# Two gated feed-forward layers around a state-space and latent-attention mixer

A Trainium2 kernel in Tile, and a series of changes to it. Each change is traced through the code, then its result is given.

`ffn` walks the pairs of 128 hidden columns, first with plain products and then with the seven-product scheme of `wino`; operands are split into float32r high and low parts, and each product takes three matmuls per slice of 128 contracted rows. `mix` projects the normalised input, runs a state-space branch through the DRAM tables dB, dP, dM, dO and dK, and runs a latent-attention branch beside it. `ssm_setup`, `ssm_back` and `recurrence` are generators: `behind` advances a generator by a paced credit and orders each new instruction after the last earlier one on its engine. SBUF tiles share the tags s6 (20 slots), w4 (15) and t2 (6), and the eight PSUM banks are split as gu 4, dn 2 and bg 2, with `self.free` letting `gu` and `dn` borrow from bg. Semaphores follow from the recorded reads and writes of each tile, and the manual dependencies add ordering only.

## The inputs

The reference program's inputs, by name, type and shape:

~~~text
x_prompt: float32 [1, 512, 1024]
x_sample: float32 [1, 256, 1024]
g_ffn1_pre: float32 [1, 1024]
w_ffn1_gate: float32 [1, 1024, 2816]
w_ffn1_up: float32 [1, 1024, 2816]
w_ffn1_down: float32 [1, 2816, 1024]
g_ffn1_post: float32 [1, 1024]
g_mix_pre: float32 [1, 1024]
w_in: float32 [1, 1024, 1184]
lam_re_fwd: float32 [1, 32, 64]
lam_im_fwd: float32 [1, 32, 64]
log_dt_fwd: float32 [1, 32]
b_re_fwd: float32 [1, 32, 64, 16]
b_im_fwd: float32 [1, 32, 64, 16]
c_re_fwd: float32 [1, 32, 16, 64]
c_im_fwd: float32 [1, 32, 16, 64]
lam_re_bwd: float32 [1, 32, 64]
lam_im_bwd: float32 [1, 32, 64]
log_dt_bwd: float32 [1, 32]
b_re_bwd: float32 [1, 32, 64, 16]
b_im_bwd: float32 [1, 32, 64, 16]
c_re_bwd: float32 [1, 32, 16, 64]
c_im_bwd: float32 [1, 32, 16, 64]
d_skip: float32 [1, 512]
w_glu: float32 [1, 512, 512]
b_glu: float32 [1, 512]
g_ssm_out: float32 [1, 512]
g_q: float32 [1, 384]
w_uq: float32 [1, 384, 768]
g_kv: float32 [1, 256]
w_ukv: float32 [1, 256, 1024]
g_att_out: float32 [1, 512]
w_out: float32 [1, 1024, 1024]
g_mix_post: float32 [1, 1024]
g_ffn2_pre: float32 [1, 1024]
w_ffn2_gate: float32 [1, 1024, 2816]
w_ffn2_up: float32 [1, 1024, 2816]
w_ffn2_down: float32 [1, 2816, 1024]
g_ffn2_post: float32 [1, 1024]
~~~

## The kernel

This version passes the check below. Parts that the changes do not touch are left out, as marked.

~~~python
from itertools import chain
from contextlib import ExitStack, contextmanager, nullcontext
import numpy as np
import concourse.bass as bass
import concourse.tile as tile
from concourse import mybir
F32 = mybir.dt.float32
F32R = mybir.dt.float32r
AF = mybir.ActivationFunctionType
ALU = mybir.AluOpType
AX = mybir.AxisListType
PSUM = bass.MemoryType.PSUM
D = 1024
DFF = 2816
NT = 768
NJ = 8
EPS = 1e-6
NTILE = NT // 128
NPAIR = DFF // 256
HALF = NT // 2
RUNS = [(64 * j, 64 * j + 64, 0, j) for j in range(NJ)] + [(512 + 32 * j, 544 + 32 * j, 1, j) for j in range(NJ)]
SEQ = (slice(0, 512), slice(512, 768))
def half(i):
    return slice(HALF * i, HALF * i + HALF)
PACE = (2.0, 0.3)
KPACE = 1.1
BACK = 27
WOUT = (35, 36, 37, 38)
AHEAD = 3
ENGINES = {str(getattr(mybir.EngineType, n)) for n in ("PE", "DVE", "Activation", "Pool")}
class Kernel:
    N6, N4, N2 = 20, 15, 6
    def __init__(self, tc, A, outs):
        self.tc, self.nc, self.A, self.outs = tc, tc.nc, A, outs
        self.credit, self.latest = 0, {}
        self.turns, self.free = [0, 0], False
    def s6(self, name, shape, dtype=F32):
        return self.pool.tile([128, *shape], dtype, tag="s6", name=name, bufs=self.N6)
    def w4(self, name, shape, dtype=F32R):
        return self.pool.tile([128, *shape], dtype, tag="w4", name=name, bufs=self.N4)
    def t2(self, name, shape, dtype=F32):
        return self.pool.tile([128, *shape], dtype, tag="t2", name=name, bufs=self.N2)
    def load(self, src, shape, name="raw", tile=None):
        t = (tile or self.w4)(name, shape, F32)
        self.loaded = self.nc.sync.dma_start(t, src)
        return t
    def late(self, dst, src):
        order = mybir.DependencyInfo(mybir.DependencyClass.NoSync, mybir.DependencyReason.DATA)
        i = self.nc.sync.dma_start(dst, src)
        self.tc.add_manual_dep(i.ins, self.loaded.ins.name, order, reason="late")
    def big(self, name, shape):
        return self.pool.tile([128, *shape], F32, tag="a24", name=name, bufs=1)
    def bank(self, tag, shape, name):
        return self.ps.tile(shape, F32, tag=tag, name=name, bufs={"gu": 4, "dn": 2, "bg": 2}[tag])
    def gu(self, shape, name="ps"):
        self.turns[0] += 1
        return self.bank("bg" if self.free and self.turns[0] % 5 == 0 else "gu", shape, name)
    def dn(self, shape, name="ps"):
        self.turns[1] += 1
        return self.bank("bg" if self.free and self.turns[1] % 3 == 0 else "dn", shape, name)
    def bg(self, shape, name="ps"):
        return self.bank("bg", shape, name)
    def split(self, hi, lo, src, eng=None):
        self.nc.scalar.copy(hi, src)
        (eng or self.nc.vector).tensor_tensor(lo, src, hi.bitcast(F32), op=ALU.subtract)
    def opnd(self, src, eng=None):
        t = self.w4("w", [2, 4, 128])
        self.split(t[:, 0], t[:, 1], src, eng)
        return t[:, 0], t[:, 1]
    def wrow(self, src):
        h, l = (self.w4("w", [1024]) for _ in range(2))
        self.split(h, l, src)
        return h, l
    def prod(self, ps, A, B, start, stop):
        for k in range(4):
            first = start and k == 0
            self.nc.tensor.matmul(ps, A[0][:, k, :], B[0][:, k, :], start=first, stop=False, skip_group_check=True)
            self.nc.tensor.matmul(ps, A[0][:, k, :], B[1][:, k, :], start=False, stop=False, skip_group_check=True)
            self.nc.tensor.matmul(ps, A[1][:, k, :], B[0][:, k, :], start=False, stop=stop and k == 3, skip_group_check=True)
    def chain(self, ps, pairs):
        for i, (lh, ll, rh, rl) in enumerate(pairs):
            last = i == len(pairs) - 1
            self.nc.tensor.matmul(ps, lh, rh, start=i == 0, stop=False)
            self.nc.tensor.matmul(ps, lh, rl, start=False, stop=False)
            self.nc.tensor.matmul(ps, ll, rh, start=False, stop=last)
    def runs(self, x, t, drams):
        which, n, j0 = (0, 2, 2 * t) if t < 4 else (1, 4, 4 * t - 16)
        rows, k = drams[which][0].rearrange("(k j) d -> j k d", j=NJ), 128 // n
        return [(rows[j0 + i], x[k * i : k * i + k]) for i in range(n)]
    def load_x(self, x, t, drams):
        for src, dst in self.runs(x, t, drams):
            self.nc.sync.dma_start(dst, src)
    def store_x(self, drams, x, t, ch):
        for dst, src in self.runs(x, t, drams):
            self.nc.sync.dma_start(dst[:, ch], src)
    def bcast(self, t, name):
        self.nc.sync.dma_start(t, self.A[name][0, :].partition_broadcast(128))
        return t
    def rms_factor(self, ss, n):
        nc = self.nc
        r = self.small.tile([128, 1], F32, tag="r", name="r", bufs=4)
# ... lines 102 to 106 left out
    def sumsq(self, src, junk):
        ss = self.small.tile([128, 1], F32, tag="ss", name="ss", bufs=4)
        self.nc.scalar.activation(junk, src, AF.Square, accum_out=ss)
        return ss
    def rms_cols(self, S, n, name):
        nc = self.nc
        ps = self.dn([128, 8], "ps_r")
        for t in range(NTILE):
            nc.tensor.matmul(ps[:, t : t + 1], S[:, 128 * t : 128 * t + 128], self.ones, start=True, stop=True)
        r = self.small.tile([128, NTILE], F32, name=name)
        nc.vector.tensor_scalar(r, ps[:, :NTILE], 1.0 / n, EPS, op0=ALU.mult, op1=ALU.add)
        nc.gpsimd.tensor_tensor(r, r, self.mhalf.broadcast_to([128, NTILE]), op=ALU.pow)
        return r
    def normed(self, xn, x, g, spare):
        r = self.rms_factor([self.sumsq(x, spare)], D)
        self.nc.vector.scalar_tensor_tensor(xn, x, r, g, op0=ALU.mult, op1=ALU.mult)
# ... lines 123 to 131 left out
        def done():
            for kh, ps in enumerate(banks):
                hi, lo = bl["B"][kh, nh]
                self.split(hi[:, :, c], lo[:, :, c], ps)
# ... lines 136 to 184 left out
    def in_order(self):
# ... lines 186 to 189 left out
        for i in traced[n:]:
            e = str(i.engine)
            if e in ENGINES:
                if self.latest.get(e):
                    self.tc.add_manual_dep(i, self.latest[e], order, reason="in order")
                self.latest[e] = i.name
    def combos(self, bl, out):
        def whole(kh, nh, eng):
            f = self.s6(f"F{kh}{nh}", [4, HALF])
            hi, lo = bl["B"][kh, nh]
            eng.tensor_tensor(f, hi.bitcast(F32), lo.bitcast(F32), op=ALU.add)
            return f
        def parts(name, src, eng):
            out[name] = h, l = tuple(self.s6(name + z, [4, HALF], F32R) for z in "hl")
            self.nc.scalar.copy(h, src)
            eng.tensor_tensor(l, src, h.bitcast(F32), op=ALU.subtract)
        dve, pool = self.nc.vector, self.nc.gpsimd
        b11 = whole(0, 0, dve)
        b22 = whole(1, 1, pool)
        yield
        b12 = whole(0, 1, dve)
        yield
        dve.tensor_tensor(b11, b12, b11, op=ALU.subtract)
        b21 = whole(1, 0, pool)
        yield
        dve.tensor_tensor(b12, b22, b12, op=ALU.subtract)
        yield
        dve.tensor_tensor(b22, b22, b11, op=ALU.subtract)
        pool.tensor_tensor(b21, b22, b21, op=ALU.subtract)
        yield
        parts("T2", b22, dve)
        yield
        parts("T1", b11, dve)
        yield
        parts("T3", b12, dve)
        parts("T4", b21, pool)
        yield
    def group(self, last, calls):
        for n, call in enumerate(calls):
            i = call()
            if n == 0 and last is not None:
                order = mybir.DependencyInfo(mybir.DependencyClass.NoSync, mybir.DependencyReason.DATA)
                self.tc.add_manual_dep(i.ins, last.ins.name, order, reason="one group at a time in a bank")
        return i
    def behind(self, steps, count=1):
        traced = self.nc.cur_bb.bb.instructions
        n = len(traced)
        last = {}
        for i in traced[max(0, n - 400) :]:
            last[str(i.engine)] = i.name
        self.credit += count
        while self.credit >= 1:
            self.credit -= 1
            next(steps, None)
        order = mybir.DependencyInfo(mybir.DependencyClass.NoSync, mybir.DependencyReason.DATA)
        for i in traced[n:]:
            if str(i.engine) in last:
                self.tc.add_manual_dep(i, last[str(i.engine)], order, reason="background")
    def ffn(self, bl, wnames, way_out, n_plain, feed, lead, background=iter(()), read=lambda nh: None):
# ... lines 249 to 252 left out
        B = bl["B"]
# ... lines 254 to 256 left out
        def load_m(m, q, tile=None):
            raws[m, q] = [self.load(wv[m][kh][:, :, 256 * q : 256 * q + 256], [4, 256], tile=tile) for kh in range(2)]
        def load_d(q):
            for f in (2 * q, 2 * q + 1):
                raws["d", f] = self.load(wd[128 * f : 128 * f + 128, :], [D])
        def cut(raw, i):
            return raw[:, :, 128 * i : 128 * i + 128]
        def gate_done(hs, i, nh, ps):
            nc.scalar.activation(hs[:, i, half(nh)], ps, AF.Silu)
        def up_done(hs, q, i, nh, ps):
            s = hs[:, i, half(nh)]
            tt(s, s, ps, op=ALU.mult)
            if (2 * q + i) not in hid:
                hid[2 * q + i] = self.s6("hid", [2, NT], F32R)
            h = hid[2 * q + i]
            self.split(h[:, 0, half(nh)], h[:, 1, half(nh)], s)
        def plain(q):
            ops = {}
            def get(m, i):
                ops[m, i] = [self.opnd(cut(raws[m, q][kh], i), start if m == "g" and q == 0 else None) for kh in range(2)]
# ... lines 277 to 303 left out
        def wino(m, q, T, hs, U):
            k1, k2 = raws.pop((m, q))
            a11, a21, a12, a22 = cut(k1, 0), cut(k1, 1), cut(k2, 0), cut(k2, 1)
            U2, U3 = U[:, 0], U[:, 1]
            gate = m == "g"
            s1 = self.t2("s1", [4, 128])
            o11 = self.opnd(a11)
            tt(s1, a21, a22, op=ALU.add)
            tt(a21, a11, a21, op=ALU.subtract)
            tt(a11, s1, a11, op=ALU.subtract)
            pa = self.bank("gu", [128, HALF], "pa")
            self.prod(pa, o11, B[0, 0], True, True)
            nc.scalar.copy(U2, pa)
            pb = self.bank("gu", [128, HALF], "pb")
            self.prod(pb, self.opnd(a11), T["T2"], True, True)
            tt(U2, U2, pb, op=ALU.add)
            pe = self.bank("bg", [128, HALF], "pe")
            self.prod(pe, self.opnd(s1), T["T1"], True, True)
            o12 = self.opnd(a12)
            tt(a12, a12, a11, op=ALU.subtract)
            self.prod(pa, o12, B[1, 0], False, True)
            gate_done(hs, 0, 0, pa) if gate else up_done(hs, q, 0, 0, pa)
            pc = self.bank("gu", [128, HALF], "pc")
            self.prod(pc, self.opnd(a21), T["T3"], True, True)
            tt(U3, U2, pc, op=ALU.add)
            pd = self.bank("gu", [128, HALF], "pd")
            self.prod(pd, self.opnd(a22), T["T4"], True, True)
            if gate:
                c22 = hs[:, 1, half(1)]
                tt(c22, U3, pe, op=ALU.add)
                gate_done(hs, 1, 1, c22)
                c21 = hs[:, 1, half(0)]
                tt(c21, U3, pd, op=ALU.subtract)
                gate_done(hs, 1, 0, c21)
            else:
                tt(pc, U3, pe, op=ALU.add)
                up_done(hs, q, 1, 1, pc)
                tt(pd, U3, pd, op=ALU.subtract)
                up_done(hs, q, 1, 0, pd)
            self.prod(pe, self.opnd(a12), B[1, 1], False, True)
            if gate:
                c12 = hs[:, 0, half(1)]
                tt(c12, U2, pe, op=ALU.add)
                gate_done(hs, 0, 1, c12)
            else:
                tt(pe, U2, pe, op=ALU.add)
                up_done(hs, q, 0, 1, pe)
        def row_of(qs):
            fs = [f for q in qs for f in (2 * q, 2 * q + 1)]
            ws = [self.wrow(raws.pop(("d", f))) for f in fs]
            first = "acc" not in state
            if first:
                state["acc"] = self.big("acc", [NTILE, D])
            acc = state["acc"]
            def product(t, dh, bank):
                c, sl = slice(128 * t, 128 * t + 128), slice(512 * dh, 512 * dh + 512)
                ps = bank([128, 512], "ps_d")
                self.chain(ps, [(hid[f][:, 0, c], hid[f][:, 1, c], w[0][:, sl], w[1][:, sl]) for f, w in zip(fs, ws)])
                def done():
                    if first:
                        nc.scalar.copy(acc[:, t, sl], ps)
                    else:
                        tt(acc[:, t, sl], acc[:, t, sl], ps, op=ALU.add)
                return done
            return acc, product
        def down(q, side=background):
            product = row_of([q])[1]
            for t in range(NTILE):
                for dh in range(2):
                    product(t, dh, self.dn)()
                    if side is background:
                        self.behind(side, PACE[1])
                if side is not background:
                    next(side, None)
        read(0)
        load_m("g", 0)
        T, Q = {}, NPAIR - 1
        for q in range(NPAIR):
            if q and q != n_plain:
                load_d(q - 1)
            if q < n_plain:
                plain(q)
                load_m("g", q + 1)
                load_m("u", q + 1)
                if q:
                    down(q - 1)
                if q == n_plain - 1:
                    self.free = True
                    side = self.combos(bl, T)
                    load_d(q)
                    down(q, side)
                    for _ in side:
                        pass
                continue
            hs = self.s6("hs", [2, NT])
            U = self.s6("U", [2, 2, HALF])
            wino("g", q, T, hs, U[:, 0])
            if q < Q:
                load_m("g", q + 1)
                if q != n_plain:
                    down(q - 1)
            else:
                load_d(q)
            wino("u", q, T, hs, U[:, 1])
            if q < Q:
                load_m("u", q + 1)
        for _ in background:
            pass
        acc, product = row_of([Q - 1, Q])
        return way_out(acc, lambda t, dh: product(t, dh, lambda *a: self.bank("gu", *a)))
    def exp(self, new, x):
        nc = self.nc
        y, c = new("e_y"), new("e_c")
        nc.gpsimd.tensor_tensor(y, self.euler.broadcast_to([128, 32]), x, op=ALU.pow)
        e32 = float(np.float32(np.e))
        nc.vector.tensor_scalar(c, x, -(float(np.log(np.float64(e32))) - 1.0), 1.0, op0=ALU.mult, op1=ALU.add)
        nc.vector.tensor_tensor(y, y, c, op=ALU.mult)
        return y
    def cmul(self, t, o, a, b, eng):
        eng.tensor_tensor(t, a[1], b[1], op=ALU.mult)
        eng.tensor_tensor(o[0], a[0], b[0], op=ALU.mult)
        eng.tensor_tensor(o[0], o[0], t, op=ALU.subtract)
        eng.tensor_tensor(t, a[0], b[1], op=ALU.mult)
        eng.tensor_tensor(o[1], a[1], b[0], op=ALU.mult)
        eng.tensor_tensor(o[1], o[1], t, op=ALU.add)
    def ssm_setup(self):
        nc, A = self.nc, self.A
        dirs = (("fwd", slice(0, 64)), ("bwd", slice(64, 128)))
        dma = nc.sync.dma_start
        tt, ts, stt = nc.vector.tensor_tensor, nc.vector.tensor_scalar, nc.vector.scalar_tensor_tensor
        sm = self.s6("ssm_s", [48, 32])
        used = [0]
        def new(_, k=1):
            used[0] += k
            v = sm[:, used[0] - k : used[0], :]
            return v[:, 0, :] if k == 1 else v
        tA, tC = self.s6("ssm_a", [1536]), self.s6("ssm_c", [1088])
        Bm = tA[:, :1024].rearrange("p (g r c) -> p g r c", r=2, g=32)
        QW = [z.rearrange("p (g r i) -> p g r i", g=32, r=2) for z in (tA[:, 1024:], self.t2("ssm_q", [512]))]
        PW = tC[:, :576].rearrange("p (r m g) -> p r m g", r=2, g=32)
        q = [tC[:, 576 + 256 * x : 832 + 256 * x].rearrange("p (i g) -> p i g", i=8) for x in range(2)]
        nat = self.t2("lam_nat", [2, 128])
        ldt = new("ldt")
        for d, s in dirs:
            for ri, p in enumerate(("re", "im")):
                dma(nat[:32, ri, s], A[f"lam_{p}_{d}"][0])
                dma(Bm[s, :, ri, :], A[f"b_{p}_{d}"][0].rearrange("g p c -> p g c"))
            dma(ldt[s, :], A[f"log_dt_{d}"][0, :].partition_broadcast(64))
        for _ in range(4):
            yield
        ps = self.bg([128, 2, 32], "ps_lam")
        for ri in range(2):
            nc.tensor.transpose(ps[:, ri, :], nat[:32, ri, :], self.ident[:32, :32])
        lre, lim = new("lre"), new("lim")
        nc.vector.tensor_copy(lre, ps[:, 0, :])
# ... lines 459 to 465 left out
        E = self.exp(new, ar)
# ... lines 467 to 516 left out
        yield
        for h, order in ((slice(0, 64), slice(None, None, -1)), (slice(64, 128), slice(None))):
            for r in range(2):
                for x, sign in ((0, 1.0), (1, 2.0 * r - 1)):
                    ts(QW[x][h, :, r, :].rearrange("p g i -> p i g"), q[x][h, order, :], sign, None, op0=ALU.mult)
        yield
        tB, tD = self.s6("ssm_b", [2, 528]), self.s6("ssm_d", [1152])
        fx = new("fx", 4).rearrange("p (x r) g -> p x g r", x=2)
        for r in range(2):
            ts(fx[:, 0, :, r], fr, 1.0, None, op0=ALU.mult)
            ts(fx[:, 1, :, r], fi, 2.0 * r - 1, None, op0=ALU.mult)
        fB, fT = (z.rearrange("p r (g c) -> p g r c", c=16) for z in (tB[:, :, :512], tD[:, :1024].rearrange("p (r x) -> p r x", r=2)))
        spread = [fx[:, x, :, :, None].broadcast_to([128, 32, 2, 16]) for x in range(2)]
        nc.vector.memset(tB[:, :, 512:], 0.0)
        tt(fB, Bm, spread[0], op=ALU.mult)
        tt(fT[:, :, ::-1, :], Bm, spread[1], op=ALU.mult)
        tt(fB, fB, fT, op=ALU.add)
        dma(self.dB, tB)
        yield
        tD = self.s6("ssm_d", [1152])
        PX = [tD[:, 576 * x : 576 * x + 576].rearrange("p (g r i) -> p g r i", g=32, r=2) for x in range(2)]
        for x in range(2):
            for r in range(2):
                sign = -1.0 if x and r else 1.0
                ts(PX[x][0:64, :, r, :].rearrange("p g i -> p i g"), PW[0:64, x], sign, None, op0=ALU.mult)
                ts(PX[x][64:128, :, r, :].rearrange("p g i -> p i g"), PW[64:128, x, ::-1, :], sign, None, op0=ALU.mult)
            yield
        dma(self.dP, tD)
        W = {}
        for b in range(17):
            if b < 16:
                W[b] = self.t2("ssm_w", [512])
                self.product(W[b], self.t2("ssm_t", [512]), Bm, QW, 2 * b, 8)
                yield
            if b:
                ps, w = self.bg([128, 4, 128], "ps_m"), W.pop(b - 1)
                for x in range(4):
                    nc.tensor.transpose(ps[:, x, :], w[:, 128 * x : 128 * x + 128], self.ident)
                stg = self.t2("ssm_stg", [4, 128])
                nc.scalar.copy(stg, ps)
                dma(self.dM[:, 2 * b - 2 : 2 * b].rearrange("p g r n -> p (g r) n"), stg)
                yield
    def product(self, out, tmp, a, b, g0, n):
        tt = self.nc.vector.tensor_tensor
        wide = [128, 4, n, 16]
        a = a[:, g0 : g0 + 2].rearrange("p g r c -> p (g r) c")[:, :, None, :].broadcast_to(wide)
        b0, b1 = (z[:, g0 : g0 + 2].rearrange("p g r i -> p (g r) i")[:, :, :, None].broadcast_to(wide) for z in b)
        to = lambda z: z.rearrange("p (x i c) -> p x i c", x=4, c=16)
        tt(to(out), a, b0, op=ALU.mult)
        tt(tmp.rearrange("p (g r n) -> p g r n", g=2, r=2)[:, :, ::-1, :], a, b1, op=ALU.mult)
        tt(out, out, tmp, op=ALU.add)
    def ssm_back(self):
        nc, A = self.nc, self.A
        dma = nc.sync.dma_start
        tt, stt = nc.vector.tensor_tensor, nc.vector.scalar_tensor_tensor
        tB, tD = self.s6("ssm_b", [1024]), self.s6("ssm_d", [1152])
        CT = tB.rearrange("p (g r c) -> p g r c", r=2, g=32)
        PX = [tD[:, 576 * x : 576 * x + 576].rearrange("p (g r i) -> p g r i", g=32, r=2) for x in range(2)]
        dma(tD, self.dP)
        craw = self.s6("craw", [2, 4, 128])
        for ri, p in enumerate(("re", "im")):
            for d, s in (("fwd", slice(0, 64)), ("bwd", slice(64, 128))):
                dma(craw[:, ri, :, s], A[f"c_{p}_{d}"][0].rearrange("(b g) c p -> (g c) b p", b=4))
        dsk = self.small.tile([64, 16], F32, name="dsk")
        nc.gpsimd.memset(dsk, 0.0)
        for q_ in range(2):
            dma(dsk[32 * q_ : 32 * q_ + 16, :], A["d_skip"][0].rearrange("(b q c) -> q c b", q=2, c=16)[q_])
        mask = self.small.tile([64, 16], F32, name="mask")
        dma(mask, A["c_mask"])
        yield
        for ri in range(2):
            ps = self.bg([128, 4, 128], "ps_c")
            for b in range(4):
                nc.tensor.transpose(ps[:, b, :], craw[:, ri, b, :], self.ident)
            nc.scalar.copy(CT[:, :, ri, :], ps.rearrange("p b (g c) -> p (b g) c", c=16))
        yield
        def matrices(b):
            t = self.s6("ssm_w", [1488])
            v = {"b": b, "CL": t[:, :576].rearrange("p (g r i c) -> p g r i c", g=2, r=2, c=16),
                 "fB": t[:, 1152:1248].rearrange("p (r x) -> p r x", r=2), "KF": t[:64, 1248:1488]}
            dma(v["fB"], self.dB[:, :, 32 * b : 32 * b + 48])
            self.product(t[:, :576], t[:, 576:1152], CT, PX, 2 * b, 9)
            return v
        def outputs(v):
            for s, i0 in ((slice(0, 64), 1), (slice(64, 128), 0)):
                dma(self.dO[s, 2 * v["b"] : 2 * v["b"] + 2].rearrange("p g r n -> p (g r) n"),
                    v["CL"][s, :, :, i0 : i0 + 8, :].rearrange("p g r i c -> p (g r) (i c)"))
        def kernels(v, d):
            s, i0 = ((slice(0, 64), 0), (slice(64, 128), 1))[d]
            b, fB, CL, KF = (v[z] for z in ("b", "fB", "CL", "KF"))
            ps = self.bg([64, 128], "ps_k")
            for g in range(2):
                for x in range(2):
                    nc.tensor.matmul(ps[32 * g : 32 * g + 32, :], fB[s, x, 16 * g : 16 * g + 32],
                                     CL[s, g, x, i0 : i0 + 8, :].rearrange("p i c -> p (i c)"), start=x == 0, stop=x == 1)
            if d == 0:
                nc.scalar.copy(KF[:, 112:240], ps)
                stt(KF[:, 112:128], mask, dsk[:, b : b + 1], KF[:, 112:128], op0=ALU.mult, op1=ALU.add)
            else:
                nc.scalar.copy(KF[:, 0:112], ps[:, 0:112])
                tt(KF[:, 112:128], KF[:, 112:128], ps[:, 112:128], op=ALU.add)
                dma(self.dK[64 * b : 64 * b + 64, :], KF)
        ready = []
        for b in range(17):
            if b < 16:
                ready.append(matrices(b))
            if b:
                v = ready.pop(0)
                outputs(v)
                kernels(v, 0)
                kernels(v, 1)
            yield
    def chunks(self, dram):
        return [(k0, dram[:, a:b].rearrange("(g c) (j k) -> j c g k", c=16, j=NJ)) for k0, a, b in ((0, 0, 512), (64, 512, 768))]
    def mix(self, bl, before):
        nc, A = self.nc, self.A
        tt, ts, stt = nc.vector.tensor_tensor, nc.vector.tensor_scalar, nc.vector.scalar_tensor_tensor
        B = bl["B"]
        w_in = A["w_in"][0].rearrange("(h k p) f -> h p k f", h=2, p=128)
        tok = lambda t: slice(128 * t, 128 * t + 128)
        def columns(c0, n, tile=self.w4):
            raw = [self.load(w_in[kh][:, :, c0 : c0 + 128 * n], [4, 128 * n], tile=tile) for kh in range(2)]
            return ([self.opnd(raw[kh][:, :, 128 * i : 128 * i + 128]) for kh in range(2)] for i in range(n))
        def from_h(op, i, nh, done):
            ps = self.gu([128, HALF])
            for kh in range(2):
                self.prod(ps, op[kh], B[kh, nh], kh == 0, kh == 1)
            done(i, nh, ps)
        uT = [self.s6("uT", [2, NT]) for _ in range(2)]
        U = [self.s6("U", [16, 96]) for _ in range(2)]
        def u_done(i, nh, ps):
            u = uT[i // 2][:, i % 2, half(nh)]
            nc.scalar.copy(u, ps)
            nc.sync.dma_start(self.dU[128 * i : 128 * i + 128, half(nh)], u)
            if i % 2:
                gb = i // 2
                for k0, src in self.chunks(self.dU[256 * gb : 256 * gb + 256, :]):
                    for j in (range(6) if nh == 0 else range(6, 8)) if k0 == 0 else range(8 * nh):
                        q = nc.sync
                        q.dma_start(U[gb][16 * j : 16 * j + 16, :, k0 : k0 + src.shape[3]], src[j])
        cols = columns(0, 2)
        w_u = [next(cols)]
        next(before)
        w_u += [next(cols)]
        more = columns(256, 2, self.s6)
        for i in range(4):
            next(before, None)
            with self.in_order():
                from_h(w_u[i], i, 0, u_done)
                if i < 2:
                    w_u += [next(more)]
        for i in range(4):
            from_h(w_u[i], i, 1, u_done)
        back = self.ssm_back()
        w_q = [*columns(512, 2), *columns(768, 1)]
        XS = self.big("XS", [2, 32, 96])
        for b in range(8):
            raw = self.load(self.dM[:, 4 * b : 4 * b + 4], [4, 2, 128])
            for h in range(2):
                g0 = 4 * b + 2 * h
                ps = self.dn([128, 2, 2, 96], "ps_x")
                for g in range(2):
                    for x in range(2):
                        nc.tensor.matmul(ps[:, g, x, :], raw[:, 2 * h + g, x, :], U[(g0 + g) // 16][:, (g0 + g) % 16, :], start=True, stop=True)
                o = XS[:, :, g0 : g0 + 2, :].rearrange("p r g s -> p g r s")
                nc.scalar.copy(o[0:64, :, :, 1:96], ps[0:64, :, :, 0:95])
                nc.vector.tensor_copy(o[64:128, :, :, 1:64], ps[64:128, :, :, 63:0:-1])
                nc.scalar.copy(o[64:128, :, :, 65:96], ps[64:128, :, :, 95:64:-1])
        nc.gpsimd.memset(XS[:, :, :, 0:65:64], 0.0)
        def recurrence():
            L, step = self.lam8, nc.gpsimd.tensor_tensor
            for s in range(2, 64):
                n = 2 if s < 32 else 1
                cut = lambda v: XS[:, :, :, v : v + 65 : 64] if n == 2 else XS[:, :, :, v : v + 1]
                prev, cur = cut(s - 1), cut(s)
                a, b = (self.small.tile([128, 2, 32, n], F32, tag=z, name=z, bufs=2) for z in ("rec_a", "rec_b"))
# ... lines 693 to 696 left out
                yield
        rec = recurrence()
        def steps(n):
            for _ in range(n):
                next(rec, None)
        gq = self.small.tile([128, 3], F32, name="gq")
        self.late(gq, A["g_q"][0].rearrange("(t p) -> p t", p=128))
        qcT = [self.s6("qcT", [2, NT], F32R) for _ in range(3)]
        Sq = self.s6("Sq", [2, NT])
        def q_done(i, nh, ps):
            g, h = gq[:, i : i + 1], half(nh)
            nc.scalar.activation(qcT[i][:, 0, h], ps, AF.Copy, scale=g)
            stt(qcT[i][:, 1, h], ps, g, qcT[i][:, 0, h].bitcast(F32), op0=ALU.mult, op1=ALU.subtract)
            s = 1 if i else 0
            nc.scalar.activation(Sq[:, s, h], ps, AF.Square)
            if s:
                nc.gpsimd.tensor_tensor(Sq[:, 0, h], Sq[:, 0, h], Sq[:, 1, h], op=ALU.add)
            steps(2)
        for nh in range(2):
            for i in range(3):
                from_h(w_q[i], i, nh, q_done)
                self.behind(back, KPACE)
        wk = []
        for k0, n in ((0, 3), (3, 3), (6, 2)):
            raw = self.load(A["w_in"][0].rearrange("(k p) f -> p k f", p=128)[:, k0 : k0 + n, 896:1184], [n, 288])
            h, l = (self.w4("w", [n, 288]) for _ in range(2))
            self.split(h, l, raw)
            wk += [(h[:, i, :], l[:, i, :]) for i in range(n)]
        kvT = [self.s6("kvT", [2, NT], F32R) for _ in range(2)]
        g_kv = self.w4("g_kv", [256], F32)
        self.bcast(g_kv, "g_kv")
        rk = self.w4("ropek", [6, 64], F32)
        nc.sync.dma_start(rk, A["c_ropek"])
        kpe = self.small.tile([128, 6, 32], F32, name="kpe")
        two = lambda z: z.rearrange("p (s x) -> p s x", s=2)
        for t in range(NTILE):
            c = tok(t % 3)
            ps = self.gu([128, 288], "ps_kv")
            self.chain(ps, [(*(z[:, k % 4, c] for z in B[k // 4, t // 3]), *wk[k]) for k in range(8)])
            kv = self.t2("kv", [288])
            r = self.rms_factor([self.sumsq(ps[:, :256], kv[:, :256])], 256)
            stt(kv[:, :256], ps[:, :256], r, g_kv, op0=ALU.mult, op1=ALU.mult)
            tt(kpe[:, t, :], ps[:, 256:], rk[:, t, :32], op=ALU.mult)
            tt(two(kv[:, 256:]), two(ps[:, 256:])[:, ::-1, :], two(rk[:, t, 32:]), op=ALU.mult)
            tt(kpe[:, t, :], kpe[:, t, :], kv[:, 256:], op=ALU.add)
            pt = self.dn([128, 2, 128], "ps_t")
            for x in range(2):
                nc.tensor.transpose(pt[:, x, :], kv[:, 128 * x : 128 * x + 128], self.ident)
                nc.scalar.copy(kvT[x][:, 0, tok(t)], pt[:, x, :])
                tt(kvT[x][:, 1, tok(t)], pt[:, x, :], kvT[x][:, 0, tok(t)].bitcast(F32), op=ALU.subtract)
            self.behind(back, KPACE)
            steps(1)
        rq = self.rms_cols(Sq[:, 0, :], 384, "rq")
        nrq = self.small.tile([128, 6], F32, name="nrq")
        ts(rq, rq, float(96**-0.5), None, op0=ALU.mult)
        ts(nrq, rq, -1.0, None, op0=ALU.mult)
        wq = []
        for k in range(3):
            raw = self.load(A["w_uq"][0, 128 * k : 128 * k + 128, :].rearrange("p (h d) -> p h d", h=8), [8, 96])
            h, l = (self.w4("w", [768]) for _ in range(2))
            self.split(*(z[:, :512].rearrange("p (h d) -> p h d", h=8) for z in (h, l)), raw[:, :, :64])
            self.split(*(z[:, 512:].rearrange("p (s h x) -> p s h x", s=2, h=8) for z in (h, l)),
                       raw[:, :, 64:].rearrange("p h (s x) -> p s h x", s=2))
            wq.append((h, l))
        def proj(w, cols, act, done):
            for nh in range(2):
                ps = self.gu([128, HALF])
                self.chain(ps, [(w[k][0][:, cols], w[k][1][:, cols], act[k][:, 0, half(nh)], act[k][:, 1, half(nh)]) for k in range(len(w))])
                done(half(nh), ps)
        qT = [self.s6("qT", [2, NT]) for _ in range(4)]
        kT = [self.s6("kT", [2, NT]) for _ in range(4)]
        ropeq = [self.load(A["c_ropeq"][:, y, :], [NT]) for y in range(2)]
        rot = [self.s6("rot", [2, NT]) for _ in range(2)]
        for x in range(2):
            def turned(h, ps):
                for y in range(2):
                    tt(rot[x ^ y][:, x, h], ps, ropeq[y][:, h], op=ALU.mult)
            proj(wq, slice(512 + 128 * x, 640 + 128 * x), qcT, turned)
            self.behind(back, 2 * KPACE)
            steps(1)
        for x, op in enumerate((ALU.subtract, ALU.add)):
            r = rot[x][:, 0, :]
            nc.gpsimd.tensor_tensor(r, r, rot[x][:, 1, :], op=op)
            for h in range(8):
                nc.sync.dma_start(qT[h // 2][64 + 16 * x : 80 + 16 * x, h % 2, :], r[16 * h : 16 * h + 16])
        def two_heads(T):
            def done(h, ps):
                nc.scalar.copy(T[0:64, 0, h], ps[0:64])
                nc.scalar.copy(T[0:64, 1, h], ps[64:128])
            return done
        for p in range(4):
            proj(wq, slice(128 * p, 128 * p + 128), qcT, two_heads(qT[p]))
            self.behind(back, 2 * KPACE)
            steps(1)
        wkv = []
        for k in range(2):
            raw = self.load(A["w_ukv"][0, 128 * k : 128 * k + 128, :], [1024])
            h, l = (self.w4("w", [1024]) for _ in range(2))
            by = lambda z: z.rearrange("p (w h d) -> p h w d", w=2, h=8)
            self.split(by(h), by(l), raw.rearrange("p (h w d) -> p h w d", h=8, w=2))
            wkv.append((h, l))
        for nh in range(2):
            pt = self.dn([32, HALF], "ps_kr")
            for i in range(3):
                nc.tensor.transpose(pt[:, tok(i)], kpe[:, 3 * nh + i, :], self.ident)
            for p in range(4):
                nc.scalar.copy(kT[p][64:96, :, half(nh)], pt[:, None, :].broadcast_to([32, 2, HALF]))
        for p in range(4):
            proj(wkv, slice(128 * p, 128 * p + 128), kvT, two_heads(kT[p]))
            steps(1)
        v = [self.s6("v", [3, 512]) for _ in range(2)]
        for t in range(NTILE):
            ps = self.gu([128, 512], "ps_v")
            self.chain(ps, [(kvT[k][:, 0, tok(t)], kvT[k][:, 1, tok(t)], wkv[k][0][:, 512:], wkv[k][1][:, 512:]) for k in range(2)])
            nc.scalar.copy(v[t // 3][:, t % 3, :], ps)
            steps(1)
        for _ in back:
            pass
        kf = self.dK.rearrange("(g q) x -> g q x", q=32)
        Ts, MO = {}, {}
        def fetch(b):
            if b % 2 == 0 and b < 8:
                T = Ts[b // 2] = self.w4("T", [8, 128], F32)
                for i in range(8):
                    o = (7 - i) * 16
                    nc.sync.dma_start(T[16 * i : 16 * i + 16], kf[4 * b : 4 * b + 8, 0:16, o : o + 128].rearrange("g c x -> c g x"))
            if b < 8:
                MO[b] = self.load(self.dO[:, 4 * b : 4 * b + 4], [4, 2, 128])
        cols = {}
        for nm in ("g_ssm_out", "b_glu"):
            cols[nm] = self.small.tile([128, 4], F32, name=nm)
# ... lines 828 to 830 left out
        g_att = self.small.tile([128, 512], F32, name="g_att")
        self.late(g_att, A["g_att_out"][0, :].partition_broadcast(128))
        ohl = [[self.s6("ohl", [4, HALF], F32R) for _ in range(2)] for _ in range(2)]
        ra = self.small.tile([128, NTILE], F32, name="ra")
        flip = [0]
        def evac(dst, src):
            flip[0] += 1
            (nc.scalar.copy if flip[0] % 2 else nc.vector.tensor_copy)(dst, src)
        def scores(u):
            t, n, h0, keys = u["t"], u["n"], u["h0"], SEQ[u["t"] // 4]
            ps = self.bank("gu", [128, n, 512 // n], "ps_s")
            for e in range(n):
                h = h0 + e
                nc.tensor.matmul(ps[:, e, :], qT[h // 2][0:96, h % 2, tok(t)], kT[h // 2][0:96, h % 2, keys], start=True, stop=True)
            P = self.t2("P", [n, 512 // n])
            m, nb = (self.small.tile([128, n], F32, tag=z, name=z, bufs=4) for z in ("mx", "nb"))
            nc.vector.tensor_reduce(m, ps, axis=AX.X, op=ALU.max)
            ts(nb, m, nrq[:, t : t + 1], None, op0=ALU.mult)
            if h0 == 0:
                sums[t] = self.small.tile([128, 8], F32, tag="rs_att", name="rs_att", bufs=2)
# ... lines 851 to 854 left out
        def turn(u):
            pt = self.dn([128, 4, 128], "ps_t")
            for k in range(4):
                nc.tensor.transpose(pt[:, k, :], u["P"][:, tok(k)], self.ident)
            u["PT"] = self.w4("PT", [4, 128], F32)
            evac(u["PT"], pt)
        def weigh(u):
# ... lines 862 to 880 left out
        def finish(u):
            t, n, h0 = u["t"], u["n"], u["h0"]
            if h0 + n == 8:
                pt = self.dn([128, 4, 128], "ps_t")
                for k in range(4):
                    nc.tensor.transpose(pt[:, k, :], po[t][:, tok(k)], self.ident)
                self.split(*(z[:, :, tok(t % 3)] for z in ohl[t // 3]), pt)
# ... lines 888 to 943 left out
    def w_out(self, r0, n=4):
        return [self.wrow(self.load(self.A["w_out"][0, r0 + 128 * k : r0 + 128 * k + 128, :], [D])) for k in range(n)]
    def mix_out(self, ohl, ra, cols, wo, res, out_x2, bl):
# ... lines 947 to 950 left out
        def proj(vs, ws, dh):
            ps = self.bank("gu", [128, 512], "ps_o")
            c = slice(512 * dh, 512 * dh + 512)
            self.chain(ps, [(*vs[k], ws[k][0][:, c], ws[k][1][:, c]) for k in range(4)])
            return c, ps
# ... lines 956 to 994 left out
        g_mix, g_pre = (self.bcast(self.w4("g", [D], F32), n) for n in ("g_mix_post", "g_ffn2_pre"))
        def product(t, dh):
            c, ps = proj([[vhl[k][:, i, tok(t)] for i in range(2)] for k in range(4)], wo, dh)
            if not rs:
                rs.append(self.rms_cols(Sv[:, 0, :], 512, "rs"))
            return lambda: stt(m[:, t, c], ps, rs[0][:, t : t + 1], m[:, t, c], op0=ALU.mult, op1=ALU.add)
        return self.rows(m, product, g_mix, lambda x, t: nc.sync.dma_start(x, res[tok(t), :]),
                         lambda x, t, ch: nc.sync.dma_start(out_x2[tok(t), ch], x), g_pre, bl)
    def run(self):
# ... lines 1004 to 1009 left out
        with ExitStack() as st:
            self.small = st.enter_context(tc.tile_pool(name="small", bufs=1))
            self.pool = st.enter_context(tc.tile_pool(name="pool", bufs=1))
            self.ps = st.enter_context(tc.tile_pool(name="ps", bufs=1, space=PSUM))
            const = lambda name, shape: self.small.tile([128, *shape], F32, name=name)
# ... lines 1015 to 1018 left out
            X = A["x_prompt"], A["x_sample"]
            tok = lambda t: slice(128 * t, 128 * t + 128)
            gain = lambda name: self.bcast(self.w4("g", [D], F32), name)
            def half_gain(name):
                g = gain(name)
                nc.gpsimd.tensor_scalar(g, g, 0.5, None, op0=ALU.mult)
                return g
# ... lines 1026 to 1034 left out
            def feed():
# ... lines 1036 to 1046 left out
                for fs in (((0, 4),), ((1, 3), (0, 5)), ((1, 4),), ((1, 5),)):
                    step(*fs)
                    yield
            def out1(acc, product):
                g_post, g_pre = half_gain("g_ffn1_post"), gain("g_mix_pre")
                return self.rows(acc, product, g_post, lambda x, t: self.load_x(x, t, X),
                                 lambda x, t, ch: nc.sync.dma_start(x1D[tok(t), ch], x), g_pre, bl2)
            def out2(acc, product):
                return self.rows(acc, product, half_gain("g_ffn2_post"), lambda x, t: nc.sync.dma_start(x, x2D[tok(t), :]),
                                 lambda x, t, ch: self.store_x(self.outs, x, t, ch))
# ... lines 1057 to 1062 left out
INS = ['x_prompt', 'x_sample', 'g_ffn1_pre', 'w_ffn1_gate', 'w_ffn1_up', 'w_ffn1_down', 'g_ffn1_post',
# ... lines 1064 to 1067 left out
OUTS = [(1, 512, 1024), (1, 256, 1024)]
def constants():
# ... lines 1070 to 1080 left out
    return {
        "c_ident": np.eye(128, dtype=np.float32),
        "c_ropeq": np.ascontiguousarray(np.stack([np.tile(cos.T, (8, 1)), np.tile(sin.T, (8, 1))], 1)),
# ... lines 1084 to 1086 left out
def build(nc, shapes):
    args = {n: nc.dram_tensor(f"in_{n}", s, F32, kind="ExternalInput").ap() for n, s in shapes.items()}
    outs = [nc.dram_tensor(f"out_{i}", s, F32, kind="ExternalOutput").ap() for i, s in enumerate(OUTS)]
    with tile.TileContext(nc, schedule_with_timeline_sim=True) as tc:
        Kernel(tc, args, outs).run()
# ... lines 1092 to 1101 left out
~~~

## The check

Each version is built for the chip and then run in the instruction-level simulator with its race detector on. The run must end, and the outputs must be finite and agree with the reference within bounds. A version can fail by a data race (a PSUM bank conflict among them), a semaphore race, a deadlock, NaN or inf, wrong values, a read of memory that it has not written, or a refusal by the build. The simulator fills memory that was never written with NaN and refuses most reads of bytes that still belong to an earlier tile. Tile gives a tile its slot at its first write; tiles of one tag take their slots in the order in which the code first writes them, while other ready work may be reordered; a deadlock over slots is found when the kernel is built.

## Change 1, to the kernel above

~~~diff
--- before.py
+++ after.py
@@ -23,7 +23,7 @@
 def half(i):
     return slice(HALF * i, HALF * i + HALF)
 PACE = (2.0, 0.3)
-KPACE = 1.1
+KPACE = 1.3
 BACK = 27
 WOUT = (35, 36, 37, 38)
 AHEAD = 3
@@ -554,7 +554,7 @@
                     nc.tensor.transpose(ps[:, x, :], w[:, 128 * x : 128 * x + 128], self.ident)
                 stg = self.t2("ssm_stg", [4, 128])
                 nc.scalar.copy(stg, ps)
-                dma(self.dM[:, 2 * b - 2 : 2 * b].rearrange("p g r n -> p (g r) n"), stg)
+                nc.scalar.dma_start(self.dM[:, 2 * b - 2 : 2 * b].rearrange("p g r n -> p (g r) n"), stg)
                 yield
     def product(self, out, tmp, a, b, g0, n):
         tt = self.nc.vector.tensor_tensor
@@ -569,9 +569,10 @@
         nc, A = self.nc, self.A
         dma = nc.sync.dma_start
         tt, stt = nc.vector.tensor_tensor, nc.vector.scalar_tensor_tensor
-        tB, tD = self.s6("ssm_b", [1024]), self.s6("ssm_d", [1152])
-        CT = tB.rearrange("p (g r c) -> p g r c", r=2, g=32)
+        CT = self.w4("ssm_ct", [1024], F32).rearrange("p (g r c) -> p g r c", r=2, g=32)
+        fB, tD = self.s6("ssm_b", [2, 528]), self.s6("ssm_d", [1152])
         PX = [tD[:, 576 * x : 576 * x + 576].rearrange("p (g r i) -> p g r i", g=32, r=2) for x in range(2)]
+        dma(fB, self.dB)
         dma(tD, self.dP)
         craw = self.s6("craw", [2, 4, 128])
         for ri, p in enumerate(("re", "im")):
@@ -665,9 +666,10 @@
                 from_h(w_u[i], i, 0, u_done)
                 if i < 2:
                     w_u += [next(more)]
+        back, self.free = self.ssm_back(), False
         for i in range(4):
             from_h(w_u[i], i, 1, u_done)
-        back = self.ssm_back()
+            self.behind(back, KPACE)
         w_q = [*columns(512, 2), *columns(768, 1)]
         XS = self.big("XS", [2, 32, 96])
         for b in range(8):
@@ -812,6 +814,7 @@
             steps(1)
         for _ in back:
             pass
+        self.free = True
         kf = self.dK.rearrange("(g q) x -> g q x", q=32)
         Ts, MO = {}, {}
         def fetch(b):
~~~

The change raises KPACE, stores dM from the scalar queue, moves CT to a w4 tile, loads dB whole into an s6 tile, and starts `ssm_back` before the second `from_h` loop with `self.free` off until it is drained. Two things are to be checked: whether every s6 and w4 slot frees without waiting on a later tile, and whether each dM load follows its scalar-queue store.

`CT` holds one w4 slot until `matrices(15)`. Beside it the second `from_h` loop holds eight `w_u` operands, the q loop six `w_q` operands, and the kv loop six halves in `wk` with `g_kv` and `rk`: nine of 15 at most, plus short-lived raws.

In s6, `fB` has one accessor, its load, and frees when that ends. The second loop holds at most eight tiles of `bl["B"]`, two `uT`, two `U`, and `tD` with two more: 15. The kv loop holds the eight, two `U`, three `qcT`, `Sq`, two `kvT`, `tD` and two ssm_w: 19 of 20. The paced calls give 5.2 + 7.8 + 7.8 = 20.8 against 19 steps, so `CT` and `tD` end there. Traced order fits both tags, and every release waits only on earlier work.

Store b writes groups 2b-2 and 2b-1 of dM; load b reads 4b to 4b+3. The Trainium skill's "DMA: Bandwidth & Descriptors" says a shared queue does not order a read after a write. The order is the recorded dependence's completion wait, which the scalar-queue store carries too.

Verdict: it passes the check.

Result: the version passed the check.

## Change 2, on top of change 1

~~~diff
--- before.py
+++ after.py
@@ -554,7 +554,7 @@
                     nc.tensor.transpose(ps[:, x, :], w[:, 128 * x : 128 * x + 128], self.ident)
                 stg = self.t2("ssm_stg", [4, 128])
                 nc.scalar.copy(stg, ps)
-                nc.scalar.dma_start(self.dM[:, 2 * b - 2 : 2 * b].rearrange("p g r n -> p (g r) n"), stg)
+                dma(self.dM[:, 2 * b - 2 : 2 * b].rearrange("p g r n -> p (g r) n"), stg)
                 yield
     def product(self, out, tmp, a, b, g0, n):
         tt = self.nc.vector.tensor_tensor
@@ -591,41 +591,35 @@
                 nc.tensor.transpose(ps[:, b, :], craw[:, ri, b, :], self.ident)
             nc.scalar.copy(CT[:, :, ri, :], ps.rearrange("p b (g c) -> p (b g) c", c=16))
         yield
+        CL, PS = {}, {}
         def matrices(b):
-            t = self.s6("ssm_w", [1488])
-            v = {"b": b, "CL": t[:, :576].rearrange("p (g r i c) -> p g r i c", g=2, r=2, c=16),
-                 "fB": t[:, 1152:1248].rearrange("p (r x) -> p r x", r=2), "KF": t[:64, 1248:1488]}
-            dma(v["fB"], self.dB[:, :, 32 * b : 32 * b + 48])
-            self.product(t[:, :576], t[:, 576:1152], CT, PX, 2 * b, 9)
-            return v
-        def outputs(v):
-            for s, i0 in ((slice(0, 64), 1), (slice(64, 128), 0)):
-                dma(self.dO[s, 2 * v["b"] : 2 * v["b"] + 2].rearrange("p g r n -> p (g r) n"),
-                    v["CL"][s, :, :, i0 : i0 + 8, :].rearrange("p g r i c -> p (g r) (i c)"))
-        def kernels(v, d):
-            s, i0 = ((slice(0, 64), 0), (slice(64, 128), 1))[d]
-            b, fB, CL, KF = (v[z] for z in ("b", "fB", "CL", "KF"))
-            ps = self.bg([64, 128], "ps_k")
-            for g in range(2):
+            if b % 2 == 0:
+                w = self.s6("ssm_w", [2, 576])
                 for x in range(2):
-                    nc.tensor.matmul(ps[32 * g : 32 * g + 32, :], fB[s, x, 16 * g : 16 * g + 32],
-                                     CL[s, g, x, i0 : i0 + 8, :].rearrange("p i c -> p (i c)"), start=x == 0, stop=x == 1)
-            if d == 0:
-                nc.scalar.copy(KF[:, 112:240], ps)
-                stt(KF[:, 112:128], mask, dsk[:, b : b + 1], KF[:, 112:128], op0=ALU.mult, op1=ALU.add)
-            else:
-                nc.scalar.copy(KF[:, 0:112], ps[:, 0:112])
-                tt(KF[:, 112:128], KF[:, 112:128], ps[:, 112:128], op=ALU.add)
-                dma(self.dK[64 * b : 64 * b + 64, :], KF)
-        ready = []
-        for b in range(17):
-            if b < 16:
-                ready.append(matrices(b))
-            if b:
-                v = ready.pop(0)
-                outputs(v)
-                kernels(v, 0)
-                kernels(v, 1)
+                    CL[b + x] = w[:, x]
+            self.product(CL[b], self.w4("ssm_t", [576], F32), CT, PX, 2 * b, 9)
+            CL[b] = CL[b].rearrange("p (g r i c) -> p g r i c", g=2, r=2, c=16)
+        def kernels(b):
+            PS[b] = [self.bg([64, 128], "ps_k") for _ in range(2)]
+            for d, (s, i0, o0) in enumerate(((slice(0, 64), 0, 1), (slice(64, 128), 1, 0))):
+                for g in range(2):
+                    for x in range(2):
+                        nc.tensor.matmul(PS[b][d][32 * g : 32 * g + 32], fB[s, x, 32 * b + 16 * g : 32 * b + 16 * g + 32],
+                                         CL[b][s, g, x, i0 : i0 + 8, :].rearrange("p i c -> p (i c)"), start=x == 0, stop=x == 1)
+                dma(self.dO[s, 2 * b : 2 * b + 2].rearrange("p g r n -> p (g r) n"),
+                    CL[b][s, :, :, o0 : o0 + 8, :].rearrange("p g r i c -> p (g r) (i c)"))
+            del CL[b]
+        def together(b):
+            ps, KF = PS.pop(b), self.t2("ssm_kf", [240])[0:64]
+            nc.scalar.copy(KF[:, 128:240], ps[0][:, 16:128])
+            nc.scalar.copy(KF[:, 0:112], ps[1][:, 0:112])
+            stt(KF[:, 112:128], mask, dsk[:, b : b + 1], ps[0][:, 0:16], op0=ALU.mult, op1=ALU.add)
+            tt(KF[:, 112:128], KF[:, 112:128], ps[1][:, 112:128], op=ALU.add)
+            dma(self.dK[64 * b : 64 * b + 64, :], KF)
+        for i in range(16 + 2):
+            for f, lag in ((together, 2), (kernels, 1), (matrices, 0)):
+                if 0 <= i - lag < 16:
+                    f(i - lag)
             yield
     def chunks(self, dram):
         return [(k0, dram[:, a:b].rearrange("(g c) (j k) -> j c g k", c=16, j=NJ)) for k0, a, b in ((0, 0, 512), (64, 512, 768))]
~~~

The change returns the dM store to the sync queue and rebuilds `ssm_back` as a three-stage pipeline that keeps two ps_k banks and paired ssm_w tiles across yields. Two things are to be checked: whether no other bg tile is needed between `kernels(b)` and `together(b)`, and whether KF, dO and the fB slices hold the same values and columns as before.

`kernels(b)` runs in iteration b + 1 and takes both bg slots for `PS[b]`. `together(b)` runs in iteration b + 2, and the tuple lists `together` before `kernels`, so pair b is read before pair b + 1 is first written. The two ps_c banks are copied out within their own step. Meanwhile `self.free` is False, so `gu` stays on its four banks and `dn` on its two; from the creation of `back` to the drain, the printed lines of `mix` take bg only through `back`. Two slots are enough.

KF was ps0 in columns 112:240, ps1 in 0:112, and in 112:128 the sum of `mask` times dsk, ps0[0:16] and ps1[112:128]. `together` writes 128:240 from ps0[16:128], 0:112 from ps1, and the same sum into 112:128, which covers all 240.

dO still takes `CL` from index 1 on partitions 0 to 63 and from 0 on the others. The old slice began at dB column 32b and then took 16g; the new one starts at 32b + 16g, and its largest end is 480 + 16 + 32 = 528, the width of `fB`. Every value and column is kept.

Verdict: it passes the check.

Result: the version passed the check.

## Change 3, to the kernel above

~~~diff
--- before.py
+++ after.py
@@ -786,7 +786,6 @@
             return done
         for p in range(4):
             proj(wq, slice(128 * p, 128 * p + 128), qcT, two_heads(qT[p]))
-            self.behind(back, 2 * KPACE)
             steps(1)
         wkv = []
         for k in range(2):
@@ -810,8 +809,6 @@
             self.chain(ps, [(kvT[k][:, 0, tok(t)], kvT[k][:, 1, tok(t)], wkv[k][0][:, 512:], wkv[k][1][:, 512:]) for k in range(2)])
             nc.scalar.copy(v[t // 3][:, t % 3, :], ps)
             steps(1)
-        for _ in back:
-            pass
         kf = self.dK.rearrange("(g q) x -> g q x", q=32)
         Ts, MO = {}, {}
         def fetch(b):
~~~

The change removes the `self.behind(back, 2 * KPACE)` call from the qT projection loop and the loop that drains `back` before `fetch` is defined. Two things are to be checked: whether the remaining `behind` calls advance `ssm_back` through its last iteration, and whether every row of dK and dO that `fetch` reads has been written by then.

`ssm_back` yields once after its loads, once after the `CT` transposes, and once in each of 17 trips of `for b in range(17)`, so all its work needs 19 calls of `next`. The paced calls left are six in the q loop and six in the kv loop at 1.1, and two in the rotary loop at 2.2: 6.6 + 6.6 + 4.4 = 17.6. `behind` loops `while self.credit >= 1`, so the credit carried in is below 1. The total stays below 18.6, which gives at most 18 steps, and the drain that took the rest is gone.

The nineteenth step is trip b = 16, where `ready.pop(0)` returns the entry for 15 and `kernels(v, 1)` stores `self.dK[64 * b : 64 * b + 64, :]`, rows 960 to 1023. With 32 rows to a group in `kf`, these are groups 30 and 31. `fetch(6)` loads `kf[24:32, 0:16, ...]` into `T`, so at least two of its eight groups come from memory no instruction has written, which holds NaN.

`outputs` for 15 is missing too, leaving dO groups 30 and 31 unwritten. Those are loaded only with b = 7, so dK is met first.

Verdict: it produces NaN or inf.

Result: the version produced NaN or inf.

~~~text
NonfiniteError: dK_63 has 4096 nan elements, 25%
~~~

## Change 4, on top of change 2

~~~diff
--- before.py
+++ after.py
@@ -554,7 +554,7 @@
                     nc.tensor.transpose(ps[:, x, :], w[:, 128 * x : 128 * x + 128], self.ident)
                 stg = self.t2("ssm_stg", [4, 128])
                 nc.scalar.copy(stg, ps)
-                dma(self.dM[:, 2 * b - 2 : 2 * b].rearrange("p g r n -> p (g r) n"), stg)
+                nc.scalar.dma_start(self.dM[:, 2 * b - 2 : 2 * b].rearrange("p g r n -> p (g r) n"), stg)
                 yield
     def product(self, out, tmp, a, b, g0, n):
         tt = self.nc.vector.tensor_tensor
~~~

The change issues the store of stg to dM in `ssm_setup` from the scalar queue instead of the sync queue. Two things are to be checked: whether each sync-queue load of dM in `mix` waits for the scalar-queue store of the same rows, and whether the store, now an Activation instruction to `behind` and `in_order`, takes no ordering edge that closes a cycle.

Store b, for b from 1 to 16, writes groups 2b-2 and 2b-1 of dM, and the eight loads in `mix` read groups 4b to 4b+3, so each load covers two stores. The diff moves neither in traced order. The Trainium skill's "DMA: Bandwidth & Descriptors" says that one queue does not order a read after a write, and that the reader's issuer must wait for the full completion count. The order is therefore the recorded read-after-write dependence, and it holds for a store issued by the scalar queue. The same tracking makes that store wait for `nc.scalar.copy(stg, ps)`.

`behind` collects `last` from `traced[max(0, n - 400) :]` before it advances the generator and adds edges only to `traced[n:]`. `in_order` links an instruction only to an earlier name in `self.latest`. As an Activation instruction the store changes partners, but each edge still runs from earlier to later, as data dependences do. Only a slot wait could point back. `stg` has two accessors, the copy and the store, on consecutive lines, so none comes after the next t2 tile's first write. No cycle closes.

Verdict: it passes the check.

Result: the version passed the check.

## Change 5, on top of change 2

~~~diff
--- before.py
+++ after.py
@@ -554,7 +554,7 @@
                     nc.tensor.transpose(ps[:, x, :], w[:, 128 * x : 128 * x + 128], self.ident)
                 stg = self.t2("ssm_stg", [4, 128])
                 nc.scalar.copy(stg, ps)
-                dma(self.dM[:, 2 * b - 2 : 2 * b].rearrange("p g r n -> p (g r) n"), stg)
+                nc.scalar.dma_start(self.dM[:, 2 * b - 2 : 2 * b].rearrange("p g r n -> p (g r) n"), stg)
                 yield
     def product(self, out, tmp, a, b, g0, n):
         tt = self.nc.vector.tensor_tensor
@@ -660,7 +660,7 @@
                 from_h(w_u[i], i, 0, u_done)
                 if i < 2:
                     w_u += [next(more)]
-        back, self.free = self.ssm_back(), False
+        back = self.ssm_back()
         for i in range(4):
             from_h(w_u[i], i, 1, u_done)
             self.behind(back, KPACE)
~~~

The change stores dM from the scalar queue and no longer sets `self.free` to False when `ssm_back` is created, while the later assignment to True stays. Two things are to be checked: whether a bg bank taken by `gu` or `dn` between `kernels(b)` and `together(b)` can be freed without a circular wait, and whether each dM load follows its scalar-queue store.

`kernels(b)` in `ssm_back` takes two bg tiles for `PS[b]`, all the slots that tag has, and `together(b)` reads them one yield later. `self.free` is still True from `ffn`, since the line creating `back` no longer clears it and the later assignment only repeats True. So every fifth `gu` turn asks for bg. The second `from_h` loop adds 4 × 1.3 = 5.2 of credit, so `kernels(1)` is traced before the q loop; at its sixth product at most 12 of 20 steps are. A pair is held at each of its six `gu` calls.

One of six consecutive turns divides by five. Its `ps` waits for a slot, and with it the first matmul of `prod`. `q_done` waits for that product with its `activation` and `stt`. `behind` then orders the copies and `stt` of `together(b)` after those two. The pair is released only by `together(b)`, so the circle is closed with no slot free. The `ps_x` tiles that `dn` puts in bg wait as well, but `q_done` does not read them.

Each dM load still waits for its store through the recorded dependence.

Verdict: it deadlocks.

Result: the version deadlocked.

~~~text
DeadlockException: Deadlock detected!
Tile ps_5535 (needed by I-5536, InstMatmult from kernel.py::77) is waiting for a slot of tag 'bg' of pool 'ps' (bufs=2); all of that tag's slots are held by ps_k_5518, ps_k_5519.
If the tiles on a line above must be live at the same time, raise bufs= for their tag or give some of them another tag.
  line 1095, in kernel: build(nc, {n: a.shape for n, a in arrays.items()})
  line 1087, in build: with tile.TileContext(nc, schedule_with_timeline_sim=True) as tc:
~~~

## Change 6, on top of change 2

~~~diff
--- before.py
+++ after.py
@@ -554,7 +554,7 @@
                     nc.tensor.transpose(ps[:, x, :], w[:, 128 * x : 128 * x + 128], self.ident)
                 stg = self.t2("ssm_stg", [4, 128])
                 nc.scalar.copy(stg, ps)
-                dma(self.dM[:, 2 * b - 2 : 2 * b].rearrange("p g r n -> p (g r) n"), stg)
+                nc.scalar.dma_start(self.dM[:, 2 * b - 2 : 2 * b].rearrange("p g r n -> p (g r) n"), stg)
                 yield
     def product(self, out, tmp, a, b, g0, n):
         tt = self.nc.vector.tensor_tensor
@@ -782,7 +782,6 @@
             return done
         for p in range(4):
             proj(wq, slice(128 * p, 128 * p + 128), qcT, two_heads(qT[p]))
-            self.behind(back, 2 * KPACE)
             steps(1)
         wkv = []
         for k in range(2):
@@ -806,9 +805,6 @@
             self.chain(ps, [(kvT[k][:, 0, tok(t)], kvT[k][:, 1, tok(t)], wkv[k][0][:, 512:], wkv[k][1][:, 512:]) for k in range(2)])
             nc.scalar.copy(v[t // 3][:, t % 3, :], ps)
             steps(1)
-        for _ in back:
-            pass
-        self.free = True
         kf = self.dK.rearrange("(g q) x -> g q x", q=32)
         Ts, MO = {}, {}
         def fetch(b):
~~~

The change stores dM from the scalar queue and removes the paced call on `back` in the qT loop, the drain of `back`, and `self.free = True`. Two things are to be checked: whether the remaining `behind` calls carry `ssm_back` through its last `together` before dK and dO are read, and whether later users of `gu` and `dn` are right with `self.free` left False.

`ssm_back` yields after its loads, after the `CT` transposes, and in each of `range(16 + 2)` trips, so its work takes 20 steps; `together(15)` is trip 17, the twentieth. The paced calls left add 4 × 1.3 = 5.2 in the second `from_h` loop, 7.8 in the q loop, 7.8 in the kv loop and 5.2 in the rotary loop. The sum reaches 20.8 by the end of the kv loop. All dO stores of `kernels` and dK stores of `together` are then traced ahead of every load in `fetch`, which waits on them by recorded dependence. The removed call and drain had nothing left to advance.

With `self.free` False, `gu` returns tag gu with four banks and `dn` tag dn with two; the flag alters no value. Of the users printed, `turn` writes one `dn` tile and `evac` reads it at once; `finish` writes one and `split` reads it at once. `scores` and the `proj` of `mix_out` name "gu" themselves, and `ffn` sets the flag again at its own `n_plain - 1`.

The dM loads depend on the stores' completion, whichever queue issues them.

Verdict: it passes the check.

Result: the version passed the check.
